# A change to a kernel

A Trainium2 kernel in Tile. Each change is traced through the code before it is run; then its result is given, and at the end why.

## The inputs

From the reference program:

~~~python
D_MODEL = 1024
BATCH = 1
SEQ = 1024
DEPTH = 2
DEC_BATCH = 8
DEC_SEQ = 8
PAST_LEN = 1024
PAGE_SIZE = 128
N_META = 16
EPS = 1e-6
MASK_NEG = -1e30
A_WIDTH = D_MODEL // 2
A_HEAD = 128
A_HEADS = A_WIDTH // A_HEAD
A_CHUNK = 64
B_WIDTH = D_MODEL // 2
CONV_W = 31
C_HEADS = 8
C_HEAD_DIM = 64
C_WIDTH = C_HEADS * C_HEAD_DIM
C_KV_HEADS = 2
C_KV_WIDTH = C_KV_HEADS * C_HEAD_DIM
IDX_HEADS = 4
IDX_DIM = 64
TOPK_MAX = 256
Q_BLOCK = 128
ROPE_THETA = 500000.0
ROT_DIM = C_HEAD_DIM // 4
IDX_SCALE = (IDX_HEADS * IDX_DIM) ** -0.5
IN_SIZES = (A_WIDTH, A_WIDTH, A_WIDTH, A_WIDTH, 2 * B_WIDTH, B_WIDTH, C_WIDTH, C_KV_WIDTH, C_KV_WIDTH, IDX_HEADS * IDX_DIM, IDX_DIM, IDX_HEADS, C_WIDTH, 3 * D_MODEL)
N_IN = sum(IN_SIZES)
F32 = jnp.float32
kernel_name = 'hybrid_hgrn2_conformer_dsa_step'
_drawn_inputs = setup_inputs
def setup_inputs(seed: int = 0) -> dict:
    key = jax.random.key(seed)
    ks = jax.random.split(key, 32)
    n_pages = PAST_LEN // PAGE_SIZE
    used = DEC_BATCH * n_pages
    n_phys = used + max(1, used // 4)
    nrm = jax.random.normal
    page_table = jax.random.permutation(ks[0], n_phys)[:used].reshape(DEC_BATCH, n_pages).astype(jnp.int32)
    return {
        'x_prompt': nrm(ks[1], (BATCH, SEQ, D_MODEL), F32),
        'x_sample': nrm(ks[2], (DEC_BATCH, DEC_SEQ, D_MODEL), F32),
        'cache_k': nrm(ks[3], (DEPTH, n_phys, PAGE_SIZE, C_KV_HEADS, C_HEAD_DIM), F32),
        'cache_v': nrm(ks[4], (DEPTH, n_phys, PAGE_SIZE, C_KV_HEADS, C_HEAD_DIM), F32),
        'cache_kidx': nrm(ks[5], (DEPTH, n_phys, PAGE_SIZE, IDX_DIM), F32),
        'state_hgrn': 0.5 * nrm(ks[6], (DEPTH, DEC_BATCH, A_HEADS, A_HEAD, A_HEAD), F32),
        'state_conv': 0.5 * nrm(ks[7], (DEPTH, DEC_BATCH, CONV_W - 1, B_WIDTH), F32),
        'page_table': page_table,
        'meta_tokens': nrm(ks[8], (N_META, D_MODEL), F32),
        'norm_g': 1.0 + 0.05 * nrm(ks[9], (DEPTH, D_MODEL), F32),
        'w_in': nrm(ks[10], (DEPTH, D_MODEL, N_IN), F32) * D_MODEL ** -0.5,
        'b_in': 0.01 * nrm(ks[11], (DEPTH, N_IN), F32),
        'lb_logits': 0.5 * nrm(ks[12], (DEPTH, A_WIDTH), F32),
        'hgrn_norm_g': 1.0 + 0.05 * nrm(ks[13], (DEPTH, A_HEAD), F32),
        'conv_w': nrm(ks[14], (DEPTH, CONV_W, B_WIDTH), F32) * CONV_W ** -0.5,
        'conv_b': 0.01 * nrm(ks[15], (DEPTH, B_WIDTH), F32),
        'conv_ln_g': 1.0 + 0.05 * nrm(ks[16], (DEPTH, B_WIDTH), F32),
        'conv_ln_b': 0.01 * nrm(ks[17], (DEPTH, B_WIDTH), F32),
        'conv_pw': nrm(ks[18], (DEPTH, B_WIDTH, B_WIDTH), F32) * B_WIDTH ** -0.5,
        'w_pa': nrm(ks[19], (DEPTH, A_WIDTH, D_MODEL), F32) * A_WIDTH ** -0.5,
        'w_pb': nrm(ks[20], (DEPTH, B_WIDTH, D_MODEL), F32) * B_WIDTH ** -0.5,
        'w_pc': nrm(ks[21], (DEPTH, C_WIDTH, D_MODEL), F32) * C_WIDTH ** -0.5,
        'w_out': nrm(ks[22], (DEPTH, D_MODEL, D_MODEL), F32) * D_MODEL ** -0.5,
        'final_norm_g': 1.0 + 0.05 * nrm(ks[23], (D_MODEL,), F32),
    }
def setup_inputs(seed=0):
    import zlib
    import numpy as np
    out = dict(_drawn_inputs(seed))
    spreads = {}
    factors = {'b_in': 2.905,
     'conv_b': 8.0,
     'conv_ln_g': 3.577,
     'conv_ln_b': 22.724,
     'hgrn_norm_g': 2.991}
    for name, (base, spread) in spreads.items():
        noise = np.random.default_rng([zlib.crc32(name.encode()), seed]).standard_normal(out[name].shape)
        drawn = base * np.exp(spread * noise) if base else spread * noise
        out[name] = __import__('jax').numpy.asarray(drawn.astype(out[name].dtype))
    for name, factor in factors.items():
        out[name] = (out[name] * factor).astype(out[name].dtype)
    return out
~~~

## The kernel

This version passes the check below. Parts that the changes do not touch are left out, as marked.

~~~python
import numpy as np
import concourse.bass as bass
import concourse.tile as tile
import concourse.bacc as bacc
from concourse import mybir
import itertools
from contextlib import ExitStack
import concourse._compat as _compat
def _quiet(msg, *args, **kwargs):
    pass
_compat.warn_once_per_call_stack = _quiet
F32 = mybir.dt.float32
# ... lines 13 to 17 left out
OP = mybir.AluOpType
# ... lines 19 to 21 left out
DEPTH, D, NP, NS, NT = 2, 1024, 1040, 64, 1104
NIN = 8260
O_AQ, O_AF, O_AI, O_AZ, O_GA, O_GG, O_BZ = 0, 512, 1024, 1536, 2048, 2560, 3072
O_C, O_CZ, O_GATE = 3584, 4676, 5188
NTS = [(0, 384), (384, 384), (768, 336)]
TROWS = [128] * 8 + [80]
NEG = -1e30
EPS = 1e-6
CGROUPS = [(O_C + 512, 290), (O_C + 802, 290)]
BLK = {"af": 0, "aq": 4, "az": 8, "ga": 12, "gg": 16, "bz": 20, "v": 24, "q": 28, "cz": 32, "gate": 36, "pw": 60, "pa": 62,
       "pb": 66, "pc": 70, "out": 74}
# ... lines 33 to 43 stand in the diff
CPK = 16
_CONST = {}
def _layout():
# ... lines 47 to 68 left out
    up = [[t for t in range(128) if t % (2 * m) >= m] for m in (1, 2, 4, 8, 16)]
# ... lines 70 to 76 left out
    same = (r[:, None] < 16) & (r[None] <= r[:, None])
# ... lines 78 to 82 left out
    cols = np.zeros((128, 3, 80))
# ... lines 84 to 119 left out
    order = ("rc", "rs", "cm80", "selw", "cols", "hsel", "bd", "p16", "ident", "lv", "lv8", "selm", "caus")
# ... lines 121 to 126 left out
SCOFF = {}
_o = 0
for _i in range(2, 8):
    SCOFF[_i] = _o
# ... lines 131 to 137 stand in the diff
    def f(x):
        return x.bitcast(F32)
    cst = es.enter_context(tc.tile_pool(name="cst", bufs=1))
    dram = es.enter_context(tc.tile_pool(name="dram", bufs=1, space=DRAM))
    big = es.enter_context(tc.tile_pool(name="big", bufs=1))
    wst = es.enter_context(tc.tile_pool(name="wst", bufs=2))
    sm = es.enter_context(tc.tile_pool(name="sm", bufs=4))
    spl = es.enter_context(tc.tile_pool(name="spl", bufs=2))
    pmm = es.enter_context(tc.tile_pool(name="pmm", bufs=3, space=PSUM))
    plg = es.enter_context(tc.tile_pool(name="plg", bufs=1, space=PSUM))
    ptp = es.enter_context(tc.tile_pool(name="ptp", bufs=2, space=PSUM))
    pac = es.enter_context(tc.tile_pool(name="pac", bufs=1, space=PSUM))
    def mmt():
        return pmm.tile([128, 512], F32, name="mm", tag="mm")
# ... lines 152 to 160 left out
    def wtile(nm, dt=F32R):
        return wst.tile([128, 8, 128], dt, name=nm, tag=nm)
    def act_(out, in_, fn, **kw):
        S.activation(out, in_, fn, **kw)
# ... lines 165 to 173 left out
    yD = dtile("yD", [4, 128, NT])
# ... lines 175 to 191 left out
    def lower_bounds():
        for l in range(1, depth):
            pv = pvs[0][0]
# ... lines 195 to 209 left out
        wr, wh, wl = wtile("wr", F32), wtile("wh"), wtile("wl")
        Y.dma_start(wr, a["wp"][l, blk])
        S.copy(wh, wr)
        (eng or G).tensor_tensor(wl, wr, f(wh), op=OP.subtract)
        return wh, wl
    def wchunk(l, blk, eng=None):
        wh, wl = weights(l, blk, eng)
        return lambda k: wh[:, k, :], lambda k: wl[:, k, :]
    def wpair(l, blk):
        wh, wl = weights(l, blk)
        return [(lambda k, j=j: wh[:, 2 * k + j, :], lambda k, j=j: wl[:, 2 * k + j, :]) for j in range(2)]
    def dense1(w, K, xh, xl, nn, slot=None):
        wh, wl = w
        ps = (slot or mmt)()
# ... lines 224 to 228 left out
    def cols_of(t, n0, nn, k0=0):
        return lambda k: t[:, k0 + k, n0:n0 + nn]
    def stream(l, pv, chunks):
        ahead = [wchunk(l, BLK[chunks[0][0]] + chunks[0][1])]
        for i, (nm, c) in enumerate(chunks):
# ... lines 234 to 238 left out
            for n0, nn in NTS:
                ps = mmt()[:, 0:nn]
                sl = slice(n0, n0 + nn)
                for k in range(8):
                    T.matmul(ps, wh(k), XH[:, k, sl], start=(k == 0), stop=False)
                    T.matmul(ps, wh(k), XL[:, k, sl], start=False, stop=False)
                    T.matmul(ps, wl(k), XH[:, k, sl], start=False, stop=(k == 7))
                    if k == 7:
                        act_(buf[:, sl], ps, AF.Identity, bias=pv[:, bcol + c:bcol + c + 1])
# ... lines 248 to 265 stand in the diff
            for g in list(gens):
                n = next(g, None)
                if n is None:
                    gens.remove(g)
                else:
                    yield n
    class Filler:
        def __init__(self, gen):
            self.gen, self.steps = gen, 0
        def __call__(self, key, j=0):
            n = FILL[key] if isinstance(key, str) else key
            n = n[j] if isinstance(n, tuple) else n
            for _ in range(n):
                if next(self.gen, None) is None:
                    break
                self.steps += 1
            if DBG: HOOK((key, j) if isinstance(key, str) else ("upto", 0))
        def upto(self, chunk):
            self(24 * chunk - self.steps)
# ... lines 285 to 289 left out
    def norm_group(H, pv, g, r, tmp):
        n0, nn = NTS[g]
# ... lines 292 to 299 left out
    tmp0 = st0.enter_context(tc.tile_pool(name="ntmp", bufs=2))
    H0 = hpool.tile([128, 8, NT], F32, name="hT", tag="hT")
    for g, (n0, nn) in enumerate(NTS):
        for kh in range(2):
            Y.dma_start(H0[:, 4 * kh:4 * kh + 4, n0:n0 + nn], a["x"][4 * kh:4 * kh + 4, :, n0:n0 + nn].rearrange("k p n -> p k n"))
        ps = mmt()
        for k in range(8):
            sq = tmp0.tile([128, 384], F32, name="sq", tag="sq")
# ... lines 308 to 315 left out
    selw, cols, hsel = (cb[n].rearrange("p (g m) -> p g m", g=3) for n in ("selw", "cols", "hsel"))
# ... lines 317 to 322 left out
    for nm, dst in (("lv", lvu.rearrange("p g m -> p (g m)")), ("lv8", lv8u.rearrange("p g m -> p (g m)")),
                    ("selm", selm.rearrange("p g m -> p (g m)")), ("caus", caus)):
# ... lines 325 to 331 left out
    for l in range(depth):
        V.tensor_scalar(rowid[:, l], ptr, 16.0, p16[:, l:l + 1], op0=OP.mult, op1=OP.add)
    def layer(l, hst):
        pv, cw = pvs[l]
        hst.close()
        chunks = [(nm, c) for c in range(4) for nm in ("gg", "ga")]
# ... lines 338 to 359 stand in the diff
        if DBG: print("norm", fill.steps, side.n)
        with tc.tile_pool(name="hg1", bufs=1, side="right") as h1:
            for h in range(4):
# ... lines 363 to 390 stand in the diff
                brep = cpr.tile([128, 290], F32, name="brep", tag="brep")
                Y.dma_start(brep[:, 0:w], a["b_in"][l, c0:c0 + w].partition_broadcast(128))
                ch, cl = [], []
                for k2 in range(4):
                    cr = cpr.tile([128, 2, 290], F32, name="cr", tag="cr")
                    Y.dma_start(cr[:, :, 0:w], a["wc"][l, gi, k2])
                    for k in range(2):
                        h_ = cpk.tile([128, 290], F32R, name="ch", tag="ch")
                        l_ = cpk.tile([128, 290], F32R, name="cl", tag="cl")
                        S.copy(h_[:, 0:w], cr[:, k, 0:w])
                        G.tensor_tensor(l_[:, 0:w], cr[:, k, 0:w], f(h_[:, 0:w]), op=OP.subtract)
                        ch.append(h_)
                        cl.append(l_)
                for t in range(9):
                    rows, ts = TROWS[t], slice(128 * t, 128 * t + TROWS[t])
                    ps = dmt()
                    for k in range(8):
                        T.matmul(ps[0:rows, 0:w], XH[:, k, ts], ch[k][:, 0:w], start=(k == 0), stop=False)
                        T.matmul(ps[0:rows, 0:w], XH[:, k, ts], cl[k][:, 0:w], start=False, stop=False)
                        T.matmul(ps[0:rows, 0:w], XL[:, k, ts], ch[k][:, 0:w], start=False, stop=(k == 7))
                    d0 = c0 - O_C - 512
                    dst = CTr[0:rows, t, d0:d0 + w]
                    S.copy(dst, ps[0:rows, 0:w])
# ... lines 414 to 419 stand in the diff
    def rope_q():
        qv = fD["q"].rearrange("c (k f) n -> c k f n", k=2)
        rv = [rD[64 * h:64 * h + 64].rearrange("(c k e) n -> c k e n", c=4, k=2) for h in range(2)]
        with tc.tile_pool(name="rq", bufs=1) as rq:
            R, X, C, N = (rq.tile([128, NT], F32, name=nm, tag=nm) for nm in ("R", "X", "C", "N"))
            Y.dma_start(C, a["rope"][0])
            Y.dma_start(N, a["rope"][1])
            for h in range(2):
                Y.dma_start(rv[h], qv[:, :, 8 * h:8 * h + 8])
            Y.dma_start(R, rD)
            for h in range(2):
                Y.dma_start(X[64 * h:64 * h + 64], rD[64 - 64 * h:128 - 64 * h])
            V.tensor_tensor(R, R, C, op=OP.mult)
            V.tensor_tensor(X, X, N, op=OP.mult)
            V.tensor_tensor(R, R, X, op=OP.add)
            Y.dma_start(rD, R)
            for h in range(2):
                Y.dma_start(qv[:, :, 8 * h:8 * h + 8], rv[h])
    def rope(x, nh, t, rows, tmp, parts):
# ... lines 439 to 442 left out
        V.tensor_tensor(A[0:rows, 0:nh], x[:, :, 0:16], cb, op=OP.mult)
        V.tensor_tensor(B[0:rows, 0:nh, 0:8], x[:, :, 8:16], sb[:, :, 0:8], op=OP.mult)
# ... lines 445 to 451 stand in the diff
            ki8 = xc.tile([64, 80], F32, name="ki8", tag="ki8")
            for t0 in range(0, 9, 4):
                n = min(4, 9 - t0)
                ps, w = tpt(), 0
                for t in range(t0, t0 + n):
                    T.transpose(ps[0:64, w:w + TROWS[t]], CTr[0:TROWS[t], t, 512:576], ident[0:TROWS[t], 0:TROWS[t]])
                    w += TROWS[t]
                sl = slice(128 * t0, 128 * t0 + w)
                S.copy(KIH[0:64, sl], ps[0:64, 0:w])
                S.copy(KIH[64:128, sl], ps[0:64, 0:w])
                V.tensor_tensor(KIL[0:64, sl], ps[0:64, 0:w], f(KIH[0:64, sl]), op=OP.subtract)
                V.tensor_tensor(KIL[64:128, sl], ps[0:64, 0:w], f(KIH[0:64, sl]), op=OP.subtract)
# ... lines 464 to 469 stand in the diff
            def qstack(t, rows):
                ps = tpt()
                for j in range(2):
                    T.transpose(ps[:, j * rows:(j + 1) * rows], CTr[0:rows, t, 256 + 128 * j:384 + 128 * j],
# ... lines 474 to 479 left out
                V.tensor_tensor(q[64:128, :, 0, 0:rows], lo, f(q[0:64, :, 0, 0:rows]), op=OP.subtract)
# ... lines 481 to 486 left out
            nxt = qstack(7, 128)
            fill("iq")
            for i in range(7, 1, -1):
                n = 128 * (i + 1)
                q = nxt[0]
                dst = SC[:, SCOFF[i]:SCOFF[i] + n]
                for h in range(4):
                    ps = lgt()
                    for c0 in range(0, n, 512):
                        c1 = min(n, c0 + 512)
                        qk(ps[:, c0:c1], q, h, 128, c0, c1)
# ... lines 498 to 503 stand in the diff
                        rl = xt.tile([128, NT], F32, name="rl", tag="rl")
                        act_(rl[:, 0:n], ps[:, 0:n], AF.Relu)
                        V.scalar_tensor_tensor(dst, rl[:, 0:n], wsc[:, i, h:h + 1], dst, op0=OP.mult, op1=OP.add)
                dg = SC[:, SCOFF[i] + n - 128:SCOFF[i] + n]
                G.affine_select(dg, dg, pattern=[[-1, 128]], base=0, channel_multiplier=1, compare_op=OP.is_ge, fill=NEG)
            _, lo8, hi8 = nxt
# ... lines 510 to 529 left out
            def gather(g, r):
                m = 128 if g < 2 else 64
                pg, pc = lgt(), pac.tile([128, 512], F32, name="ac", tag="ac")
                for (c0, c1), dst in zip(CH, (pg[0:80, 0:512], pg[0:80, 512:1024], pc[0:80, 0:80])):
                    T.matmul(dst, ws[0:m, g, :], r[0:m, c0:c1], start=True, stop=True)
                if g == 0:
                    S.copy(SC8[0:80, 0:1024], pg[0:80])
                    V.tensor_tensor(SC8[0:80, 1024:NT], pc[0:80, 0:80], cm80[0:80], op=OP.add)
                else:
                    V.tensor_tensor(SC8[0:80, 0:1024], SC8[0:80, 0:1024], pg[0:80], op=OP.add)
                    V.tensor_tensor(SC8[0:80, 1024:NT], SC8[0:80, 1024:NT], pc[0:80, 0:80], op=OP.add)
            fill("iw")
            kraw = sample_kidx(l, 0, xt)
            for g in range(2):
                ps = lgt()
# ... lines 545 to 550 stand in the diff
                    lq = qs8[:, bb].rearrange("p h q -> p (h q)")
                    for c0 in (0, 512):
                        T.matmul(ps[32 * b:32 * b + 32, c0:c0 + 512], lq, ki[:, c0:c0 + 512], start=True, stop=True)
# ... lines 554 to 556 left out
                act_(r[:, 0:1024], ps, AF.Relu)
                act_(r[:, 1024:NT], px[:, 0:80], AF.Relu)
                fill("ir")
                gather(g, r)
                fill("ig")
# ... lines 562 to 575 left out
        G.indirect_dma_start(out=dst, out_offset=None, in_=src,
                             in_offset=bass.IndirectOffsetOnAxis(ap=rowid[:, l, bb:bb + 1], axis=0))
# ... lines 578 to 580 left out
        ps = tpt()
# ... lines 582 to 592 left out
    def topk(SC, SC8, t1):
        F = t1.tile([128, 7], I32, name="F", tag="F")
        segs = segments(SC, SC8)
        def steps(j0, j1):
            M = t1.tile([128, 7], I32, name="M", tag=f"M{j0}")
            cnt = t1.tile([128, 7], F32, name="cnt", tag=f"cnt{j0}")
            g = slice(j0, j1)
            V.memset(cnt[:, g], 0.0)
            V.memset(F[:, g], 0)
            for bit in range(31, -1, -1):
                for j in range(j0, j1):
                    s, n, rows = segs[j]
# ... lines 605 to 615 stand in the diff
        cnt = t1.tile([128, 7], F32, name="cnt", tag="cnt")
        need = t1.tile([128, 7], F32, name="need", tag="need")
        mbs = [MB8[0:80]] + [MB[:, SCOFF[i]:SCOFF[i] + 128 * (i + 1)] for i in range(2, 8)]
        for j, (s, n, rows) in enumerate(segments(SC, SC8)):
            r = slice(0, rows)
            le = t1.tile([128, NT], BF16, name="le", tag="jk")
# ... lines 622 to 632 stand in the diff
            at = st.enter_context(tc.tile_pool(name="att", bufs=2))
            pp = st.enter_context(tc.tile_pool(name="atp", bufs=8))
            def ptile(nm="P"):
                return pp.tile([128, 1024], F32, name=nm, tag="P")
# ... lines 637 to 657 left out
            def queries(i):
                qr = at.tile([128, 4, 128], F32, name="qr", tag="qr")
                Y.dma_start(qr, fD["q"][:, :, 128 * i:128 * i + 128].rearrange("c p n -> p c n"))
                Q = at.tile([128, 2, 4, 128], F32R, name="Q", tag="Q")
# ... lines 662 to 667 left out
            def scores(Q, i, k, c):
                n = 128 * (i + 1)
                ps = lgt()
                for c0 in range(0, n, 512):
                    c1 = min(n, c0 + 512)
# ... lines 673 to 676 left out
                nm = sm.tile([128, 4], F32, name="nm", tag="nm")
# ... lines 678 to 692 left out
            def values(P, i, k, oc):
# ... lines 694 to 702 left out
                acc = pac.tile([128, 512], F32, name="ac", tag="ac")
                nxt = turned(0)
                yield
                for kt in range(i + 1):
                    ph, pl = nxt
                    if kt < i:
                        nxt = turned(kt + 1)
# ... lines 710 to 718 left out
            Q = queries(7)
            fill("aq")
            for i in range(7, -1, -1):
# ... lines 722 to 737 left out
                Q = Qn
# ... lines 739 to 741 left out
    def attend_tail(l, MB8, ac, at, ptile, fill):
# ... lines 743 to 761 left out
        def load(g):
            raw = []
            for e in range(2 if g < 4 else 1):
                kr, vr = ptile("kr"), ptile("vr")
                if g < 4:
                    gather_rows(kr, a["cache_k"], l, 2 * g + e)
                    gather_rows(vr, a["cache_v"], l, 2 * g + e)
                else:
                    Y.dma_start(kr.rearrange("p (t c) -> p t c", t=8), kvv[:, :, 0:128])
                    Y.dma_start(vr.rearrange("p (t c) -> p t c", t=8), kvv[:, :, 128:256])
                raw.append((kr, vr))
            return raw
# ... lines 774 to 793 left out
        for gi, g in enumerate(order):
# ... lines 795 to 838 left out
            acc = pac.tile([128, 512], F32, name="ac", tag="ac")
# ... lines 840 to 846 left out
            on = at.tile([128, 64], F32, name="on", tag="on")
# ... lines 848 to 864 left out
    def hgrn_head(l, h, pv, h1, fill, side):
        def flat(t):
            return t.rearrange("p a b -> p (a b)")[:, 0:NT]
        Q = h1.tile([128, NT], F32, name="hQ", tag="hQ")
        K = h1.tile([128, NT], F32, name="hK", tag="hK")
        Gt = h1.tile([128, NT], F32, name="hG", tag="hG")
# ... lines 871 to 873 left out
        TT = h1.tile([128, 1104], F32, name="hT_", tag="hT_")
        KT = h1.tile([128, 9, 128], F32, name="KT", tag="KT")
        St = h1.tile([128, 9, 128], F32, name="St", tag="St")
        s0 = h1.tile([128, 8, 128], F32, name="s0", tag="s0")
        az = h1.tile([128, NT], F32, name="az", tag="az")
# ... lines 879 to 884 left out
        act_(K, Gt, AF.Sigmoid, scale=-1.0)
        act_(Gt, Gt, AF.Sigmoid)
        act_(sg, Q, AF.Sigmoid)
        G.tensor_tensor(Q, Q, sg, op=OP.mult)
# ... lines 889 to 894 left out
        G.tensor_tensor(az, az, sz, op=OP.mult)
        tof = {1: Gt, 2: TT[:, 0:552], 4: TT[:, 552:828], 8: TT[:, 828:966], 16: TT[:, 966:1031],
               32: TT[:, 1031:1063], 64: TT[:, 1063:1079], 128: TT[:, 1079:1087]}
        def up(x, m):
            return x.rearrange("p (n e m) -> p n e m", e=2, m=m)[:, :, 1, :]
        fill("h0", h)
        for t0 in range(0, 9, 4):
            ps = tpt()
            nt = min(4, 9 - t0)
            for t in range(t0, t0 + nt):
                T.transpose(ps[0:TROWS[t], 128 * (t - t0):128 * (t - t0) + 128], TT[:, 128 * t:128 * t + TROWS[t]], ident)
            S.copy(VK[0:TROWS[t0], t0:t0 + nt, :], ps[0:TROWS[t0], 0:128 * nt].rearrange("p (t n) -> p t n", t=nt))
        fill("hv")
        lg = lgt()
        for c in range(8):
            sl = slice(128 * c, 128 * c + 128)
            T.matmul(lg[:, sl], K[:, sl], Q[:, sl], start=True, stop=True)
        px = tpt()
# ... lines 913 to 920 stand in the diff
            if m <= 16:
                for c in range(8):
                    T.matmul(ps[:, 64 * c:64 * c + 64], K[:, 128 * c:128 * c + 128], up(Q[:, 128 * c:128 * c + 128], m),
                             start=True, stop=True)
                if m <= 8:
                    px = tpt()
                    T.matmul(px[0:80, 0:80], K[:, 1024:1104], Q[:, 1024:1104], start=True, stop=True)
                am = A.rearrange("p c (n e m) -> p c n e m", e=2, m=m)[:, :, :, 1, :]
                V.copy_predicated(am, lvu[:, li, :].rearrange("p (n m) -> p n m", m=m).unsqueeze(1).to_broadcast(list(am.shape)),
# ... lines 930 to 932 left out
            else:
                for b in range(64 // m):
                    r = slice(2 * m * b, 2 * m * b + m)
                    for c in range(8):
                        T.matmul(ps[r, m * c:m * c + m], K[:, 128 * c + 2 * m * b:128 * c + 2 * m * b + m],
                                 Q[:, 128 * c + 2 * m * b + m:128 * c + 2 * m * b + 2 * m], start=True, stop=True)
                    S.copy(A[r, :, 2 * m * b + m:2 * m * b + 2 * m], ps[r, 0:8 * m].rearrange("p (c n) -> p c n", c=8))
            n = NT if m < 8 else (1040 if m == 8 else 1024)
            nb = n // (2 * m)
            qv = Q[:, 0:n].rearrange("p (n e m) -> p n e m", e=2, m=m)
            kv = K[:, 0:n].rearrange("p (n e m) -> p n e m", e=2, m=m)
            tv = tof[m][:, 0:2 * nb].rearrange("p (n e) -> p n e", e=2)
            def bc(x):
# ... lines 946 to 953 stand in the diff
            nt = min(4, 9 - t0)
            for t in range(t0, t0 + nt):
                T.transpose(ps[0:TROWS[t], 128 * (t - t0):128 * (t - t0) + 128], K[:, 128 * t:128 * t + TROWS[t]], ident)
            S.copy(KT[0:TROWS[t0], t0:t0 + nt, :], ps[0:TROWS[t0], 0:128 * nt].rearrange("p (t n) -> p t n", t=nt))
        fill("hk")
        for c0 in (0, 4):
            ps = tpt()
            for c in range(c0, c0 + 4):
                T.matmul(ps[:, 128 * (c - c0):128 * (c - c0) + 128], KT[:, c, :], VK[:, c, :], start=True, stop=True)
            for c in range(c0, c0 + 4):
                u = ps[:, 128 * (c - c0):128 * (c - c0) + 128]
# ... lines 965 to 976 stand in the diff
        acc = lgt()
        for c in range(8):
            sl = slice(128 * c, 128 * c + 128)
            T.matmul(acc[:, sl], A[:, c, :], VK[:, c, :], start=True, stop=(c == 0))
            if c:
                T.matmul(acc[:, sl], Q[:, sl], St[:, c - 1, :], start=False, stop=True)
        at = pac.tile([128, 512], F32, name="ac", tag="ac")
        T.matmul(at[:, 0:80], VK[0:80, 8, :], A8, start=True, stop=False)
        T.matmul(at[:, 0:16], St[:, 7, :], Q[:, 1024:1040], start=False, stop=False)
        for b in range(8):
            T.matmul(at[:, 16 + 8 * b:24 + 8 * b], s0[:, b, :], Q[:, 1040 + 8 * b:1048 + 8 * b], start=False, stop=(b == 7))
        sq = h1.tile([128, 1024], F32, name="osq", tag="hA")
        st = h1.tile([128, 16], F32, name="ost", tag="ost")
        for c in range(8):
            sl = slice(128 * c, 128 * c + 128)
            act_(sq[:, sl], acc[:, sl], AF.Square, accum_out=st[:, c:c + 1])
        sq8 = h1.tile([128, 80], F32, name="osq8", tag="osq8")
        act_(sq8, at[:, 0:80], AF.Square)
        fill("ho")
        ps = tpt()
        T.matmul(ps[:, 0:80], ones, sq8, start=True, stop=True)
# ... lines 998 to 1006 stand in the diff
        for c0 in (0, 512):
            fill("ht")
# ... lines 1009 to 1016 stand in the diff
        G.tensor_tensor(vbd, VK[0:80, 8, :].unsqueeze(1).to_broadcast([80, 8, 128]),
                        bdm[0:80].unsqueeze(2).to_broadcast([80, 8, 128]), op=OP.mult)
        ps = lgt()
        for c in range(2):
# ... lines 1021 to 1031 stand in the diff
            sr = c1.tile([128, 2, 8, 30], F32, name="sr", tag="sr")
            G.memset(up[:, 0:30], 0.0)
            Y.dma_start(up[:, 30:1070], fD["ga"][c, :, 0:1040])
            Y.dma_start(us[:, :, 30:38], fD["ga"][c, :, 1040:1104].rearrange("p (b q) -> p b q", q=8))
            Y.dma_start(y, fD["gg"][c])
            Y.dma_start(sr[:, 0], a["state_conv"][l, c])
            G.tensor_copy(us[:, :, 0:30], sr[:, 0])
            act_(y, y, AF.Sigmoid)
            G.tensor_tensor(up[:, 30:1070], up[:, 30:1070], y[:, 0:1040], op=OP.mult)
            G.tensor_tensor(us[:, :, 30:38], us[:, :, 30:38], y[:, 1040:1104].rearrange("p (b q) -> p b q", q=8), op=OP.mult)
# ... lines 1042 to 1047 stand in the diff
                if j == 0:
                    V.tensor_scalar(yp, up[:, 0:1040], w, pv[:, 64 + c:65 + c], op0=OP.mult, op1=OP.add)
                    V.tensor_scalar(ys, us[:, :, 0:8], w, pv[:, 64 + c:65 + c], op0=OP.mult, op1=OP.add)
# ... lines 1051 to 1057 stand in the diff
        for c2 in range(2):
            t = c1.tile([128, 1070], F32, name="up", tag="up", bufs=2)[:, 0:768].rearrange("p (c n) -> p c n", c=2)
            Y.dma_start(t[:, :, 0:nn], yD[2 * c2:2 * c2 + 2, :, n0:n0 + nn].rearrange("c p n -> p c n"))
            yg += [t[:, 0, 0:nn], t[:, 1, 0:nn]]
        mu, sq = (c1.tile([128, NT], F32, name="cy", tag="cy", bufs=2)[:, 0:768].rearrange("p (c n) -> p c n", c=2)[:, :, 0:nn]
                  for _ in range(2))
        mu, r = mu[:, 0], mu[:, 1]
        ps = tpt()
# ... lines 1066 to 1089 stand in the diff
                wr = wtile("wr", F32)
                wh, wl = (c2.tile([128, 8, 128], F32R, name=nm, tag=nm) for nm in ("ph", "pl"))
                Y.dma_start(wr, a["wp"][l, BLK["pw"] + i])
                S.copy(wh, wr)
                V.tensor_tensor(wl, wr, f(wh), op=OP.subtract)
                pw += [(lambda k, j=j, w=wh: w[:, 2 * k + j, :], lambda k, j=j, w=wl: w[:, 2 * k + j, :]) for j in range(2)]
            def load(g):
# ... lines 1097 to 1103 stand in the diff
                V.tensor_tensor(BL, yg, f(BH), op=OP.subtract)
                act_(yg, bz, AF.Sigmoid)
                G.tensor_tensor(bz, bz, yg, op=OP.mult)
# ... lines 1107 to 1112 stand in the diff
                    nxt = load(g + 1)
                for c in range(4):
# ... lines 1115 to 1120 stand in the diff
        hst = ExitStack()
        zp = hst.enter_context(tc.tile_pool(name="mz", bufs=1))
        z = zp.tile([128, 8, NT], F32, name="z", tag="z")
        with tc.tile_pool(name="m1", bufs=1) as m1, tc.tile_pool(name="m2", bufs=4) as m2, \
                tc.tile_pool(name="m3", bufs=2) as m3:
            BH = m1.tile([128, 4, NT], F32R, name="BH", tag="BH")
            BL = m1.tile([128, 4, NT], F32R, name="BL", tag="BL")
            def branch(src, dh, dl, withz):
                for n0, nn in NTS:
                    sl = slice(n0, n0 + nn)
# ... lines 1131 to 1142 left out
            def product(bi, wn, xh, xl, evac):
                for cp in range(4):
                    ws = wpair(l, BLK[wn] + cp)
                    for j in range(2):
                        c = 2 * cp + j
                        for n0, nn in NTS:
                            gt = m2.tile([128, 384], F32, name="gt", tag="gt")
                            Y.dma_start(gt[:, 0:nn], fD["gate"][8 * bi + c, :, n0:n0 + nn])
                            act_(gt[:, 0:nn], gt[:, 0:nn], AF.Sigmoid)
                            ps = dense1(ws[j], 4, cols_of(xh, n0, nn), cols_of(xl, n0, nn), nn, dmt)
                            evac(c, slice(n0, n0 + nn), ps, gt[:, 0:nn])
            def eva(c, sl, ps, gt):
                V.tensor_tensor(z[:, c, sl], ps, gt, op=OP.mult)
            def evb(c, sl, ps, gt):
                V.tensor_tensor(gt, ps, gt, op=OP.mult)
                G.tensor_tensor(z[:, c, sl], z[:, c, sl], gt, op=OP.add)
            def evc(c, sl, ps, gt):
                V.tensor_tensor(gt, ps, gt, op=OP.mult)
                V.tensor_tensor(z[:, c, sl], z[:, c, sl], gt, op=OP.add)
# ... lines 1162 to 1167 stand in the diff
            branch(ocD, BH, BL, True)
# ... lines 1169 to 1174 stand in the diff
            sqs = {}
            for c in range(8):
                w = wchunk(l, BLK["out"] + c, V if gs == (2,) else G)
                hr = spt()
                Y.dma_start(hr[:, c0:c1], (hD if l else a["x"])[c, :, c0:c1])
                for g in gs:
                    n0, nn = NTS[g]
                    sl = slice(n0, n0 + nn)
                    ps = dense1(w, 8, cols_of(XH, n0, nn), cols_of(XL, n0, nn), nn, dmt)
                    V.tensor_tensor(z[:, c, sl], ps, hr[:, sl], op=OP.add)
                    sq = acc[g] if c == 0 else ntmp.tile([128, 384], F32, name="sq", tag="sq")
# ... lines 1186 to 1191 left out
            for g in gs:
                n0, nn = NTS[g]
# ... lines 1194 to 1202 left out
    def final_group(z, pv, g, r, tmp):
        n0, nn = NTS[g]
# ... lines 1205 to 1209 left out
    with tc.manual_schedule(engines=ORD) if ORD else ExitStack():
# ... lines 1211 to 1214 left out
def _arrange(x):
# ... lines 1216 to 1224 left out
    for l in range(DEPTH):
        w, b = x["w_in"][l], x["b_in"][l]
        perm = (np.arange(2)[None, :, None] * 256 + np.arange(4)[:, None, None] * 64 + np.arange(64)[None, None]).reshape(-1)
        cols = [w[:, s:s + 512] for s in (O_AF, O_AQ, O_AZ, O_GA, O_GG, O_BZ, O_AI)]
# ... lines 1229 to 1255 left out
    return tuple(np.ascontiguousarray(v) for v in [y[None, 16:NP], y[NP:].reshape(8, 8, D)] + p + s)
# ... lines 1257 to 1269 left out
~~~

## The check

Each version is built for the chip and then run in the instruction-level simulator with its race detector on. The run must end, and the outputs must be finite and agree with the reference within bounds. A version can fail by a data race, a semaphore race, a deadlock, NaN or inf, wrong values, a read of memory that it has not written, or a refusal by the build. The simulator fills memory that was never written with NaN and refuses most reads of bytes that still belong to an earlier tile. Tile gives a tile its slot at its first write; tiles of one tag take their slots in the order in which the code first writes them, while other ready work may be reordered; a deadlock over slots is found when the kernel is built.

## Change 1, to the kernel above

~~~diff
--- before.py
+++ after.py
@@ -33,11 +33,13 @@
 BCOL = {"aq": 0, "af": 4, "v": 8, "az": 12, "ga": 16, "gg": 20, "bz": 24, "cz": 28, "gate": 32, "q": 217}
 NVEC = 93 + 124 + 4
 MASK = -2.0 ** 100
-FILL = {"ik": 4, "iq": 2, "is": (4, 4, 4, 4, 4, 4), "iw": 4, "ib": 4, "ir": 4, "ig": 4, "na": (16, 16, 16), "nb": (16, 16, 16),
-        "nc": (16, 16, 16), "h0": (24, 24, 24, 24), "hv": 0, "hd": 9, "hl": (7, 7, 7, 7, 7, 7, 7), "hk": 6, "hs": 6, "ho": 6,
-        "ht": 6, "he": 0, "c0": 24, "c1": (10, 10, 10), "aq": 10, "av": (0,) * 8, "as": (4, 4, 4, 3, 3, 2, 2, 2),
+FILL = {"cp": 0, "mm": 0, "mw": 0, "ic": 20, "ik": 4, "iq": 2, "is": (4, 4, 4, 4, 4, 4), "iw": 4, "ib": 4, "ir": 4, "ig": 4, "na": (16, 16, 16), "nb": (16, 16, 16),
+        "nc": (16, 16, 16), "h0": (24, 24, 24, 24), "hv": 3, "hd": 9, "hl": (8, 10, 10, 8, 11, 10, 9), "hk": 8, "hs": 10, "ho": 6,
+        "ht": 6, "he": 0, "c0": 24, "c1": (10, 10, 10), "aq": 40, "av": (0,) * 8, "as": (4, 4, 4, 3, 3, 2, 2, 2),
         "tl": 10, "tk": 1, "ts": 4, "tp": 4, "tt": 4, "to": 3}
-SIDE = (3000, 2500, 3000, 2000, 2000, 8000, 3000, 3000)
+SIDE = {"t0": 70000, "tr": 2800, "tk": 2800, "ti": (1400, 1400, 1400, 1400, 1400, 1400), "ts": 3000, "na": 4000, "nb": 4000, "nc": 4000,
+        "hd": 3000, "hl": (2500, 2500, 2500, 2500, 2500, 4000, 8000), "hs": 1000, "hk": 2000, "ho": 2000, "ht": 2000, "he": 8000,
+        "c0": 8000, "cc": 2000}
 KSEL = 4
 DBG = 0
 ORD = {mybir.EngineType.PE}
@@ -131,7 +133,6 @@
     _o += 128 * (_i + 1)
 SCN = _o
 def trunk(tc, a, o, depth=DEPTH):
-    TA, TL, TX, TS, TO, TE, TI, TJ = SIDE
     nc = tc.nc
     V, S, G, T, Y = nc.vector, nc.scalar, nc.gpsimd, nc.tensor, nc.sync
     es = ExitStack()
@@ -248,18 +249,21 @@
                         if n0 == NTS[-1][0]:
                             S.dma_start(fD[nm][c], buf)
                     yield i
-    class After:
+    class Side:
         def __init__(self, gen):
             self.gen, self.debt, self.n = gen, 0, 0
-        def __call__(self, ins, cols):
-            self.debt += cols
-            with tc.issue_after(ins.ins):
-                while self.debt > 0:
-                    n = next(self.gen, None)
-                    if n is None:
-                        return
-                    self.debt -= n
-                    self.n += 1
+        def __call__(self, key, j=0):
+            ns = SIDE[key] if isinstance(key, str) else key
+            self.debt += ns[j] if isinstance(ns, tuple) else ns
+            while self.debt > 0:
+                n = next(self.gen, None)
+                if n is None:
+                    break
+                self.debt -= n
+                self.n += 1
+            if DBG: HOOK((key, j) if isinstance(key, str) else ("flush", 0), 1)
+        def flush(self):
+            self(10 ** 9)
     def alternate(*gens):
         gens = list(gens)
         while gens:
@@ -338,22 +342,27 @@
         chunks += [(nm, h) for h in range(4) for nm in ("v", "af", "aq", "az")]
         chunks += [(nm, c) for nm, n in (("bz", 4), ("q", 4), ("cz", 4), ("gate", 24)) for c in range(n)]
         fill = Filler(stream(l, pv, chunks))
-        cvs, ctr, scs, tks, mbs = (ExitStack() for _ in range(5))
+        cvs, ctr, scs, tks, mbs, dve = (ExitStack() for _ in range(6))
         cvp = cvs.enter_context(tc.tile_pool(name="cv1", bufs=1, side="right"))
         fill.upto(8)
+        dve.enter_context(tc.manual_schedule(engines={mybir.EngineType.DVE}))
+        taps = Side(conv(l, pv, cw, cvp))
+        taps("t0")
         ctp = ctr.enter_context(tc.tile_pool(name="ctr", bufs=1, side="right"))
         CTr = ctp.tile([128, 9, 580], F32, name="CTr", tag="CTr")
-        cproj(l, CTr)
+        fill("cp")
+        cproj(l, CTr, taps)
         scp = scs.enter_context(tc.tile_pool(name="scp", bufs=1))
         SC = scp.tile([128, SCN], F32, name="SC", tag="SC")
         SC8 = scp.tile([128, NT], F32, name="SC8", tag="SC8")
-        indexer(l, CTr, SC, SC8, fill)
+        fill("ic")
+        indexer(l, CTr, SC, SC8, fill, taps)
         ctr.close()
         tk1 = tks.enter_context(tc.tile_pool(name="tk1", bufs=1))
         steps, F = topk(SC, SC8, tk1)
-        select = alternate(steps(0, KSEL), steps(KSEL, 7))
-        side = After(select)
-        conv(l, pv, cw, cvp)
+        side = Side(alternate(steps(0, KSEL), steps(KSEL, 7)))
+        if DBG: print("taps", taps.n)
+        taps.flush()
         for g in range(3):
             conv_norm(pv, cvp, g, fill, side)
         cvs.close()
@@ -363,28 +372,28 @@
                 fill.upto(8 + 4 * h + 4)
                 hgrn_head(l, h, pv, h1, fill, side)
         if DBG: print("hgrn", fill.steps, side.n)
-        fill.upto(28)
+        side.flush()
+        if DBG: print("select", side.n)
+        fill.upto(32)
+        rope_q()
         mbp = mbs.enter_context(tc.tile_pool(name="mbp", bufs=1, side="right"))
         MB = mbp.tile([128, SCN], BF16, name="MB", tag="MB")
         MB8 = mbp.tile([128, NT], BF16, name="MB8", tag="MB8")
-        conv_out(l, pv, fill)
-        if DBG: print("conv_out", fill.steps)
-        for _ in select:
-            side.n += 1
-        if DBG: print("select", side.n)
         with tc.tile_pool(name="tk2", bufs=1) as tk2:
-            topk_masks(SC, SC8, MB, MB8, F, tk2)
+            masks = Side(topk_masks(SC, SC8, MB, MB8, F, tk2))
+            conv_out(l, pv, fill, masks)
+            if DBG: print("conv_out", fill.steps, masks.n)
+            masks.flush()
+        dve.close()
         tks.close()
         scs.close()
-        fill.upto(32)
-        rope_q()
         attention(l, MB, MB8, fill)
         if DBG: print("attention", fill.steps)
         mbs.close()
         if l == 0:
             lower_bounds()
         return merge(l, pv, fill)
-    def cproj(l, CTr):
+    def cproj(l, CTr, taps):
         with tc.tile_pool(name="cpk", bufs=CPK, side="right") as cpk, tc.tile_pool(name="cpr", bufs=2, side="right") as cpr, \
                 tc.tile_pool(name="cpt", bufs=2, side="right") as cpt:
             for gi, (c0, w) in enumerate(CGROUPS):
@@ -414,6 +423,7 @@
                     G.tensor_tensor(dst, dst, brep[0:rows, 0:w], op=OP.add)
                     if gi == 1:
                         rope(CTr[0:rows, t, 0:576].rearrange("p (h d) -> p h d", d=64), 9, t, rows, cpt, ((0, 2), (4, 9)))
+                        taps("tr")
             for dst, j0, j1 in ((kvD.rearrange("t p c -> (t p) c"), 0, 256), (o["kv"][l], 0, 256), (o["ki"][l], 512, 576)):
                 Y.dma_start(dst[0:1024].rearrange("(t p) c -> p t c", p=128), CTr[:, 0:8, j0:j1])
                 Y.dma_start(dst[1024:NT], CTr[0:80, 8, j0:j1])
@@ -445,7 +455,7 @@
         V.tensor_tensor(B[0:rows, 0:nh, 8:16], x[:, :, 0:8], sb[:, :, 8:16], op=OP.mult)
         for h0, h1 in parts:
             V.tensor_tensor(x[:, h0:h1, 0:16], A[0:rows, h0:h1], B[0:rows, h0:h1], op=OP.add)
-    def indexer(l, CTr, SC, SC8, fill):
+    def indexer(l, CTr, SC, SC8, fill, taps):
         with tc.tile_pool(name="ixc", bufs=1) as xc, tc.tile_pool(name="ixt", bufs=2) as xt:
             KIH = xc.tile([128, NT], F32R, name="KIH", tag="KIH")
             KIL = xc.tile([128, NT], F32R, name="KIL", tag="KIL")
@@ -464,6 +474,7 @@
                 if t0 == 8:
                     S.copy(ki8, ps[0:64, 0:80])
             fill("ik")
+            taps("tk")
             wsc = xc.tile([128, 9, 4], F32, name="wsc", tag="wsc")
             V.tensor_scalar(wsc[:, 0:8], CTr[:, 0:8, 576:580], 0.0625, None, op0=OP.mult)
             V.tensor_scalar(wsc[0:80, 8], CTr[0:80, 8, 576:580], 0.0625, None, op0=OP.mult)
@@ -498,6 +509,7 @@
                     if h == 1:
                         nxt = qstack(i - 1, 128) if i > 2 else qstack(8, 80)
                     fill("is", 7 - i)
+                    taps("ti", 7 - i)
                     if h == 0:
                         V.tensor_scalar(dst, ps[:, 0:n], 0.0, wsc[:, i, 0:1], op0=OP.max, op1=OP.mult)
                     else:
@@ -545,6 +557,7 @@
                 for b in range(4):
                     bb = 4 * g + b
                     ki = kraw()
+                    taps("ts")
                     if bb < 7:
                         kraw = sample_kidx(l, bb + 1, xt)
                     fill("ib")
@@ -605,11 +618,11 @@
                     jk = t1.tile([128, NT], BF16, name="jk", tag="jk")
                     V.tensor_scalar(jk[0:rows, 0:n], s, F.bitcast(F32)[0:rows, j:j + 1], None, op0=OP.is_ge, op1=OP.add,
                                     accum_out=cnt[0:rows, j:j + 1])
-                    yield n
+                    yield n + 200
                 V.tensor_scalar(M[:, g], cnt[:, g], 255.5, float(1 << bit) if bit < 31 else -1.0, op0=OP.is_lt, op1=OP.mult)
-                yield 64
+                yield 100
                 V.scalar_tensor_tensor(F[:, g], M[:, g], (1 << bit) >> 1, F[:, g], op0=OP.bitwise_xor, op1=OP.bitwise_xor)
-                yield 64
+                yield 100
         return steps, F
     def topk_masks(SC, SC8, MB, MB8, F, t1):
         v = F.bitcast(F32)
@@ -622,11 +635,16 @@
             eq = t1.tile([128, NT], BF16, name="eq", tag="eq")
             cs = t1.tile([128, NT], F32, name="cs", tag="cs")
             V.tensor_scalar(le[r, 0:n], s, v[r, j:j + 1], None, op0=OP.is_le, op1=OP.add, accum_out=cnt[r, j:j + 1])
+            yield n + 200
             V.tensor_scalar(need[r, j:j + 1], cnt[r, j:j + 1], 256.5 - n, MASK, op0=OP.add, op1=OP.mult)
             V.tensor_scalar(eq[r, 0:n], s, v[r, j:j + 1], MASK, op0=OP.is_equal, op1=OP.mult)
+            yield n + 200
             V.tensor_tensor_scan(cs[r, 0:n], eq[r, 0:n], eq[r, 0:n], 0.0, op0=OP.add, op1=OP.bypass)
+            yield n + 200
             V.scalar_tensor_tensor(eq[r, 0:n], cs[r, 0:n], need[r, j:j + 1], eq[r, 0:n], op0=OP.is_ge, op1=OP.mult)
+            yield n + 200
             V.scalar_tensor_tensor(mbs[j], le[r, 0:n], MASK, eq[r, 0:n], op0=OP.mult, op1=OP.subtract)
+            yield n + 200
     def attention(l, MB, MB8, fill):
         with ExitStack() as st:
             ac = st.enter_context(tc.tile_pool(name="atc", bufs=1))
@@ -913,8 +931,8 @@
         T.matmul(px[0:80, 0:80], K[:, 1024:1104], Q[:, 1024:1104], start=True, stop=True)
         V.tensor_tensor(A, lg.rearrange("p (c n) -> p c n", c=8), ident.unsqueeze(1).to_broadcast([128, 8, 128]), op=OP.mult)
         V.tensor_tensor(A8, px[0:80, 0:80], ident[0:80, 0:80], op=OP.mult)
-        x = V.tensor_tensor(Q, Q, Gt, op=OP.mult)
-        side(x, TA)
+        V.tensor_tensor(Q, Q, Gt, op=OP.mult)
+        side("hd")
         fill("hd")
         for li, m in enumerate((1, 2, 4, 8, 16, 32, 64)):
             ps = lg[:, 512 * (li % 2):512 * (li % 2) + 512]
@@ -946,8 +964,8 @@
                 return x.unsqueeze(2).to_broadcast([128, nb, m])
             G.tensor_tensor(kv[:, :, 0, :], kv[:, :, 0, :], bc(tv[:, :, 1]), op=OP.mult)
             V.tensor_tensor(qv[:, :, 1, :], qv[:, :, 1, :], bc(tv[:, :, 0]), op=OP.mult)
-            x = V.tensor_tensor(tof[2 * m], tv[:, :, 0], tv[:, :, 1], op=OP.mult)
-            side(x, TL + (0, 0, 0, 0, 0, TX, 2 * TX)[li])
+            V.tensor_tensor(tof[2 * m], tv[:, :, 0], tv[:, :, 1], op=OP.mult)
+            side("hl", li)
             fill("hl", li)
         for t0 in range(0, 9, 4):
             ps = tpt()
@@ -965,12 +983,12 @@
                 if c == 0:
                     V.tensor_copy(St[:, 0, :], u)
                 else:
-                    x = V.scalar_tensor_tensor(St[:, c, :], St[:, c - 1, :], tof[128][:, c:c + 1], u, op0=OP.mult, op1=OP.add)
-            side(x, TS)
+                    V.scalar_tensor_tensor(St[:, c, :], St[:, c - 1, :], tof[128][:, c:c + 1], u, op0=OP.mult, op1=OP.add)
+            side("hs")
         ps = tpt()
         T.matmul(ps[:, 0:128], KT[0:16, 8, :], VK[0:16, 8, :], start=True, stop=True)
-        x = V.scalar_tensor_tensor(St[:, 8, :], St[:, 7, :], tof[16][:, 64:65], ps[:, 0:128], op0=OP.mult, op1=OP.add)
-        side(x, TS)
+        V.scalar_tensor_tensor(St[:, 8, :], St[:, 7, :], tof[16][:, 64:65], ps[:, 0:128], op0=OP.mult, op1=OP.add)
+        side("hk")
         Y.dma_start(o["p_hgrn"][l, h], St[:, 8, :])
         fill("hs")
         oa = h1.tile([128, NT], F32, name="oa", tag="hG")
@@ -998,9 +1016,9 @@
         act_(st[:, 8:16], st[:, 0:8], AF.Sqrt, scale=1.0 / 128, bias=eps[:, 0:1])
         act_(sq8, ps[:, 0:80], AF.Sqrt, scale=1.0 / 128, bias=eps[:, 0:1])
         V.reciprocal(st[:, 8:16], st[:, 8:16])
-        x = V.tensor_tensor(sq.rearrange("p (c n) -> p c n", c=8), acc.rearrange("p (c n) -> p c n", c=8),
+        V.tensor_tensor(sq.rearrange("p (c n) -> p c n", c=8), acc.rearrange("p (c n) -> p c n", c=8),
                             st[:, 8:16].unsqueeze(2).to_broadcast([128, 8, 128]), op=OP.mult)
-        side(x, TO)
+        side("ho")
         V.tensor_tensor(oa[:, 1024:NT], at[:, 0:80], az[:, 1024:NT], op=OP.mult)
         V.reciprocal(sq8, sq8)
         V.scalar_tensor_tensor(oa[:, 1024:NT], oa[:, 1024:NT], pv[:, 76:77], sq8, op0=OP.mult, op1=OP.mult)
@@ -1009,8 +1027,8 @@
             ps = tpt()
             for j in range(4):
                 T.transpose(ps[:, 128 * j:128 * j + 128], sq[:, c0 + 128 * j:c0 + 128 * j + 128], ident)
-            x = V.scalar_tensor_tensor(oa[:, c0:c0 + 512], ps, pv[:, 76:77], az[:, c0:c0 + 512], op0=OP.mult, op1=OP.mult)
-            side(x, TO)
+            V.scalar_tensor_tensor(oa[:, c0:c0 + 512], ps, pv[:, 76:77], az[:, c0:c0 + 512], op0=OP.mult, op1=OP.mult)
+            side("ht")
         Y.dma_start(oaD[h], oa)
         fill("he")
         vbd = h1.tile([80, 8, 128], F32, name="vbd", tag="vbd")
@@ -1021,11 +1039,11 @@
             T.matmul(ps[:, 512 * c:512 * c + 512], KT[0:80, 8, :],
                      vbd[:, 4 * c:4 * c + 4, :].rearrange("p b v -> p (b v)"), start=True, stop=True)
         G.tensor_tensor(s0, s0, tof[8][:, 130:138].unsqueeze(2).to_broadcast([128, 8, 128]), op=OP.mult)
-        x = V.tensor_tensor(s0, s0, ps.rearrange("p (b v) -> p b v", b=8), op=OP.add)
-        side(x, TE)
+        V.tensor_tensor(s0, s0, ps.rearrange("p (b v) -> p b v", b=8), op=OP.add)
+        side("he")
         Y.dma_start(o["s_hgrn"][l, h], s0)
     def conv(l, pv, cw, c1):
-        for c in range(4):
+        def gated(c):
             up = c1.tile([128, 1070], F32, name="up", tag="up", bufs=2)
             us = c1.tile([128, 8, 38], F32, name="us", tag="us", bufs=2)
             y = c1.tile([128, NT], F32, name="cy", tag="cy", bufs=2)
@@ -1042,6 +1060,12 @@
             G.tensor_copy(sr[:, 1], us[:, :, 8:38])
             Y.dma_start(o["s_conv"][l, c], sr[:, 1])
             Y.dma_start(o["p_conv"][l, c], up[:, 1040:1070])
+            return up, us, y
+        nxt = gated(0)
+        for c in range(4):
+            up, us, y = nxt
+            if c < 3:
+                nxt = gated(c + 1)
             yp, ys = y[:, 0:1040], y[:, 1040:1104].rearrange("p (b q) -> p b q", q=8)
             for j in range(31):
                 w = cw[:, j, c:c + 1]
@@ -1051,7 +1075,9 @@
                 else:
                     V.scalar_tensor_tensor(yp, up[:, j:j + 1040], w, yp, op0=OP.mult, op1=OP.add)
                     V.scalar_tensor_tensor(ys, us[:, :, j:j + 8], w, ys, op0=OP.mult, op1=OP.add)
-            Y.dma_start(yD[c], y)
+                if j == 30:
+                    Y.dma_start(yD[c], y)
+                yield 1420
     def conv_norm(pv, c1, g, fill, side):
         n0, nn = NTS[g]
         yg = []
@@ -1066,24 +1092,29 @@
         for c in range(4):
             T.matmul(ps[:, 0:nn], ones, yg[c], start=(c == 0), stop=(c == 3))
         fill("na", g)
+        side("na", g)
         act_(mu, ps[:, 0:nn], AF.Copy, scale=1.0 / 512)
         ps = tpt()
         for c in range(4):
-            x = V.tensor_tensor(yg[c], yg[c], mu, op=OP.subtract)
+            V.tensor_tensor(yg[c], yg[c], mu, op=OP.subtract)
             act_(sq[:, c % 2], yg[c], AF.Square)
             T.matmul(ps[:, 0:nn], ones, sq[:, c % 2], start=(c == 0), stop=(c == 3))
-        side(x, TI)
         fill("nb", g)
+        side("nb", g)
         act_(r, ps[:, 0:nn], AF.Sqrt, scale=1.0 / 512, bias=eps[:, 0:1])
         V.reciprocal(r, r)
+        def gate(c):
+            V.scalar_tensor_tensor(yg[c], yg[c], pv[:, 72 + c:73 + c], sq[:, c % 2], op0=OP.add, op1=OP.mult)
+            Y.dma_start(yD[c, :, n0:n0 + nn], yg[c])
         for c in range(4):
             V.scalar_tensor_tensor(yg[c], yg[c], pv[:, 68 + c:69 + c], r, op0=OP.mult, op1=OP.mult)
             act_(sq[:, c % 2], yg[c], AF.Sigmoid, bias=pv[:, 72 + c:73 + c])
-            x = V.scalar_tensor_tensor(yg[c], yg[c], pv[:, 72 + c:73 + c], sq[:, c % 2], op0=OP.add, op1=OP.mult)
-            Y.dma_start(yD[c, :, n0:n0 + nn], yg[c])
-        side(x, TJ)
+            if c:
+                gate(c - 1)
+        gate(3)
         fill("nc", g)
-    def conv_out(l, pv, fill):
+        side("nc", g)
+    def conv_out(l, pv, fill, masks):
         with tc.tile_pool(name="cv2", bufs=2) as c2:
             pw = []
             for i in range(2):
@@ -1097,7 +1128,7 @@
                 n0, nn = NTS[g]
                 sl = slice(n0, n0 + nn)
                 yg, bz, BH, BL = (c2.tile([128, 4, 384], dt, name=nm, tag=nm, bufs=bf)[:, :, 0:nn]
-                                  for nm, dt, bf in (("yg", F32, 1), ("bzt", F32, 2), ("BH", F32R, 2), ("BL", F32R, 2)))
+                                  for nm, dt, bf in (("yg", F32, 1), ("bzt", F32, 2), ("BH", F32R, 2), ("BL", F32R, 1)))
                 Y.dma_start(yg, yD[:, :, sl].rearrange("c p n -> p c n"))
                 Y.dma_start(bz, fD["bz"][:, :, sl].rearrange("c p n -> p c n"))
                 S.copy(BH, yg)
@@ -1107,6 +1138,7 @@
                 return bz, BH, BL
             nxt = load(0)
             fill("c0")
+            masks("c0")
             for g, (n0, nn) in enumerate(NTS):
                 bz, BH, BL = nxt
                 if g < 2:
@@ -1115,6 +1147,7 @@
                     ps = dense1(pw[c], 4, cols_of(BH, 0, nn), cols_of(BL, 0, nn), nn)
                     V.tensor_tensor(bz[:, c], ps, bz[:, c], op=OP.mult)
                     Y.dma_start(obD[c, :, n0:n0 + nn], bz[:, c])
+                    masks("cc")
                 fill("c1", g)
     def merge(l, pv, fill):
         last = l == depth - 1
@@ -1162,6 +1195,7 @@
                 S.copy(XH[:, c, sl], z[:, c, sl])
                 V.tensor_tensor(XL[:, c, sl], z[:, c, sl], f(XH[:, c, sl]), op=OP.subtract)
             fill.upto(10 ** 6)
+            fill("mm")
             branch(oaD, XH[:, 0:4, :], XH[:, 4:8, :], False)
             branch(obD, XL[:, 0:4, :], XL[:, 4:8, :], False)
             product(0, "pa", XH[:, 0:4, :], XH[:, 4:8, :], eva)
@@ -1169,6 +1203,7 @@
             product(1, "pb", XL[:, 0:4, :], XL[:, 4:8, :], evb)
             product(2, "pc", BH, BL, evc)
         ntmp = hst.enter_context(tc.tile_pool(name="ntmp", bufs=2))
+        fill("mw")
         for gs in ((0, 1), (2,)):
             c0, c1 = NTS[gs[0]][0], NTS[gs[-1]][0] + NTS[gs[-1]][1]
             acc = {g: ntmp.tile([128, 384], F32, name="acc", tag="acc") for g in gs}
~~~

### Trace

1. The hunks in order.
 - `FILL`/`SIDE`: new keys and counts; `SIDE` becomes a dict.
 - `trunk`: the unpacking of `SIDE` goes.
 - `After` becomes `Side`: no `issue_after`, debt still carried over from call to call, plus `flush`.
 - `layer`: enters `tc.manual_schedule(engines={mybir.EngineType.DVE})`, drives `conv` as a generator, moves `rope_q` up, and interleaves `topk_masks` with `conv_out` inside pool `tk2`.
 - `cproj`, `indexer`: take `taps`.
 - `topk`: yield weights only. `topk_masks`: yields added.
 - `hgrn_head`: `side` calls by key.
 - `conv`: `gated(c)` split out and run one channel ahead (tags `up`, `us`, `cy`, `sr`).
 - `conv_norm`: the gate is delayed by one chunk.
 - `conv_out`: tag `BL` goes from 2 slots to 1, with `masks` calls.
 - `merge`: two fills of 0.

2. Keys and indices. `taps("ti", 7 - i)` with i = 7..2 gives 0..5, and the tuple has six entries. `side("hl", li)` has seven entries for li = 0..6. "na", "nb" and "nc" are plain integers, so j is ignored. `flush` passes an integer, which `isinstance(key, str)` sends to the other arm. All yields are nonzero numbers, so `None` means only the end. "cp", "ic", "mm" and "mw" exist in `FILL`. The names close.

3. `conv` ahead by one. Are more than two `cy`, `up` or `us` tiles live? At c=0, tiles 0 and 1 exist. At c=1, `gated(2)` needs tile 0's slot. Tile 0's last accesses are the j=30 taps and `if j == 30: Y.dma_start(yD[c], y)`, both traced before that point. At c=3 no further tile is asked for. `sr` has one slot, but its uses all lie inside one `gated` call. Trips: `taps("t0")` with 70000/1420 runs 50 yields, so c=0 ends and c=1 has 19 steps. The total is 124, and `taps.flush()` precedes `conv_norm`. The inputs `fD["ga"]` and `fD["gg"]` come from the first 8 chunks, which `fill.upto(8)` finishes (192 steps, the store before the last yield). Closed.

4. `conv_norm`. Does the delayed gate read an overwritten `sq`? c=0 writes half 0. c=1 writes half 1, then `gate(0)` reads half 0. c=2 writes half 0 after that read, then `gate(1)` reads half 1. c=3 writes half 1, `gate(2)` reads half 0, and `gate(3)` reads half 1. The arithmetic is unchanged. Closed.

5. `topk` and masks. F must be final before `topk_masks` compares with it: `side.flush()` runs before `masks` is made. The scores SC stay allocated until `scs.close()`, after `masks.flush()`. MB is complete before `attention`. Tags `jk`, `eq` and `cs` have one slot each, and their users in one trip j all precede the next trip. Closed.

6. `rope_q` moved. It reads `fD["q"]`; chunks 28..31 are q, and `fill.upto(32)` stands directly before it. `conv_out` needs bz, chunks 24..27, also done. Pool `rq` opens after `hg1` has closed. Closed.

7. Space in `conv_out`. `cv2` holds yg 6144 + bzt 12288 + BH 12288 + BL 6144 + ph/pl 16384 = 53248 bytes, against 59392 before. `tk2` adds 2208 + 2208 + 4416 and small tiles, about 8.9 KB. The net growth is about 2.8 KB. The constant tiles are left out, so the total cannot be formed.

8. `BL` with one slot. `load(g)` makes the tile and first writes it with `V.tensor_tensor(BL, yg, f(BH), op=OP.subtract)`. The loop reads
 `bz, BH, BL = nxt`, then for g<2 `nxt = load(g + 1)`, and only afterwards `ps = dense1(pw[c], 4, cols_of(BH, 0, nn), cols_of(BL, 0, nn), nn)`.
 So at g=0 the code writes BL(1) before the matmuls that read BL(0). Does that only delay BL(1), or does it block?
 The slot of BL(0) is released after all its accessors, including the matmuls of c=3 at g=0. With a free VectorE order, the subtract for BL(1) could wait while the evacuations of group 0 go ahead. The new version holds VectorE in code order from `dve.enter_context(...)` to `dve.close()`, and `conv_out` lies inside that span.

9. The VectorE sequence at g=0, in code order:
 - subtract into BL(1), waiting for the release of BL(0);
 - `V.tensor_tensor(bz[:, c], ps, bz[:, c], op=OP.mult)` for c=0, with mask work after it;
 - the same for c=1, 2, 3.
 On TensorE, `dense1` is called without `slot`, so `slot or mmt` takes tag `mm` from `pmm`, which has `bufs=3`. c=0, 1 and 2 can take at most three slots (fewer if `fill` has left a stream group open). c=3 needs a fourth tile, hence the release of an earlier one.
 Who frees it? The `mm` tile of c=0 is read only by the VectorE multiply for c=0, which sits behind the subtract into BL(1).
 If an older stream tile is among the three, its evacuation is on ScalarE (`act_(buf[:, sl], ps, ...)`). That returns at most the slots already counted, so there are never more than three.

10. The cycle: BL(1)'s subtract waits for the c=3 matmuls on BL(0). Those wait for an `mm` slot. That slot waits for the c=0 multiply, which waits behind the subtract in the fixed VectorE order. Can another engine break it? S, G and the DMA queues read neither BL(0) nor those `mm` tiles. TensorE cannot finish c=3 without a PSUM slot, since its only output path is PSUM, as the Trainium skill's PSUM page states. No semaphore or mask step cuts the chain.

11. Would the old version meet it? It had `BL` with 2 slots and no VectorE order. BL(1) then took the second slot at once, and BL(2) at g=1 needed only BL(0), whose readers were already traced. So the fault comes from the pair of changes. BH keeps 2 slots and yg is finished inside `load`, so neither adds a cycle.

12. Remaining places. In `hgrn_head` the selection steps use no PSUM and write only `tk1` tiles, so the fixed order adds no wait on later work. In `indexer`, the taps stand ahead of later VectorE work and only delay it. `merge` runs after `dve.close()`, with two empty fills.

13. Weighing. Values, indices and lifetimes close in steps 2 to 6, and space is left open. The slot cycle of steps 8 to 10 needs only the printed slot counts, `bufs=3` for `mm`, four channel chunks per group, and VectorE held in code order. It arises on every schedule of layer 0, and since it is over slots the build finds it. The only doubt is whether `manual_schedule` holds the order strictly. The forecast is a deadlock at build in `conv_out`.

Verdict before the run: it deadlocks (chance of passing: 7 in 100).

### Result

The version deadlocked.

~~~text
DeadlockException: Deadlock detected!
Tile bzt_7666 (needed by I-7670, InstDMACopy from kernel.py::1133) is waiting for a slot of tag 'bzt' (without tag= or offset=, a tile's tag is its name) of pool 'cv2' (bufs=2); all of that tag's slots are held by bzt_7431, bzt_7545.
Tile mm_7594 (needed by I-7595, InstMatmult from kernel.py::226) is waiting for a slot of tag 'mm' (without tag= or offset=, a tile's tag is its name) of pool 'pmm' (bufs=3); all of that tag's slots are held by mm_7519, mm_7554, mm_7575.
Tile wh_7766 (needed by I-7769, InstTensorCopy from kernel.py::213) is waiting for a slot of tag 'wh' (without tag= or offset=, a tile's tag is its name) of pool 'wst' (bufs=2); all of that tag's slots are held by wh_7263, wh_7487.
Tile yg_7665 (needed by I-7669, InstDMACopy from kernel.py::1132) is waiting for a slot of tag 'yg' (without tag= or offset=, a tile's tag is its name) of pool 'cv2' (bufs=1); all of that tag's slots are held by yg_7544.
Tile wr_8063 (needed by I-8066, InstDMACopy from kernel.py::212) is waiting for a slot of tag 'wr' (without tag= or offset=, a tile's tag is its name) of pool 'wst' (bufs=2); all of that tag's slots are held by wr_7765, wr_7977.
Tile BL_7547 (needed by I-7551, InstTensorTensor from kernel.py::1135) is waiting for a slot of tag 'BL' (without tag= or offset=, a tile's tag is its name) of pool 'cv2' (bufs=1); all of that tag's slots are held by BL_7433.
If the tiles on a line above must be live at the same time, raise bufs= for their tag or give some of them another tag.
  line 1301, in kernel: with tile.TileContext(nc) as tc:
~~~

## Trying a fix

Steps 8 to 10 found it. BL_7547 (I-7551) waits for BL_7433; behind it in VectorE order stand the multiplies freeing mm_7554 and mm_7575. By the numbering, mm_7519 is likely step 9's open stream group, so mm_7594 is already c=2. `load(g + 1)` belongs behind the channel loop.

~~~diff
--- before.py
+++ after.py
@@ -1142,6 +1142,4 @@
             for g, (n0, nn) in enumerate(NTS):
                 bz, BH, BL = nxt
-                if g < 2:
-                    nxt = load(g + 1)
                 for c in range(4):
                     ps = dense1(pw[c], 4, cols_of(BH, 0, nn), cols_of(BL, 0, nn), nn)
@@ -1149,4 +1147,6 @@
                     Y.dma_start(obD[c, :, n0:n0 + nn], bz[:, c])
                     masks("cc")
+                if g < 2:
+                    nxt = load(g + 1)
                 fill("c1", g)
     def merge(l, pv, fill):
~~~

The BL subtract now follows all four multiplies of its group, so every mm slot they free is reachable, even with one held by an open stream group. The load still precedes `fill("c1", g)` and the next group's matmuls. No pool grows, and BL keeps one slot. Remaining risks are a later deadlock under the VectorE order, in this layer or the next, and the space total that step 7 leaves open. Chance of passing: 77 in 100.

The patched version passed the check.

The run confirms the forecast: with the patched order the build ends and the outputs agree; it was not run on a chip. The patch cures the fault, for the check, and keeps `BL` at one slot. It gives up the early place of the next group's loads and `S.copy(BH, yg)`, which could have stayed. The subtract had to move, and with it the sigmoid `act_(yg, bz, AF.Sigmoid)` and the multiply after it, because the sigmoid overwrites the `yg` that the subtract reads. That mm_7519 is an open stream group remains a guess at left-out lines. No other printed place needs mending.

## Why change 1 failed

A write that waits for a slot must not stand, in a fixed engine order, ahead of work that the slot's readers need in order to finish. The rule comes from the message, which counts slots per tag, and from the code, which holds VectorE in order. In the kernel before change 1, `BL` had two slots and VectorE was not held.

On a chip. The build stops while the instructions are being ordered, so no program exists and nothing reaches a chip.

The trace in hindsight. Steps 8 to 10 decided it. On the `mm` tiles one statement fails, and one names a later channel than the run did. Step 9's "c=3 needs a fourth tile" is true as a bound, but the block likely came at c=2, which the bracket in step 9 allowed for. The statement that fails is in step 10: "S, G and the DMA queues read neither BL(0) nor those `mm` tiles". The oldest of the held tiles is likely a stream tile, which ScalarE reads in `act_(buf[:, sl], ps, ...)`; its remaining matmuls would stand behind the blocked one on TensorE, so the cycle holds. Step 2's "All yields are nonzero numbers" is also false if it takes in `stream`, whose `yield i` gives 0 for the first chunk; nothing follows from it, since the code tests for `None`. The result settles step 13's doubt whether `manual_schedule` holds the order strictly. Step 7's space question closes too: the patched version has the same pools and passed. No second fault showed.

To carry over. Where an engine's order is fixed, check for each of its writes that may wait for a slot whether it stands ahead of work that the readers of the tile in that slot need to finish. Here a prefetched tile whose tag had one slot stood ahead of the evacuations.
